# A change to a kernel

A Trainium2 kernel in raw Bass. Each change is traced through the code before it is run; then its result is given, and at the end why.

## The inputs

From the reference program:

~~~python
D_MODEL = 1024
BATCH = 1
SEQ = 1024
DEPTH = 1
N_MEM = 256
HEAD_DIM = 64
MIX_WIDTH = D_MODEL
NSA_HEADS = (MIX_WIDTH // 2) // HEAD_DIM
NSA_KV_GROUPS = 2
NSA_HPG = NSA_HEADS // NSA_KV_GROUPS
NSA_WIDTH = NSA_HEADS * HEAD_DIM
NSA_KV_WIDTH = NSA_KV_GROUPS * HEAD_DIM
CMP_BLOCK = 32
CMP_STRIDE = 16
CMP_HIDDEN = 2 * HEAD_DIM
SEL_BLOCK = 64
SEL_TOPK = 8
WINDOW = 512
Q_BLOCK = 128
RET_HEADS = (MIX_WIDTH - NSA_WIDTH) // HEAD_DIM
RET_WIDTH = RET_HEADS * HEAD_DIM
RET_CHUNK = 128
ROPE_BASE = 10000.0
PROJ_WIDTH = NSA_WIDTH + 6 * NSA_KV_WIDTH + 3 * NSA_HEADS + 4 * RET_WIDTH
PROJ_SPLIT_POINTS = (NSA_WIDTH, NSA_WIDTH + 6 * NSA_KV_WIDTH,
                     NSA_WIDTH + 6 * NSA_KV_WIDTH + 3 * NSA_HEADS)
MEM_HEADS = 4
MEM_WIDTH = MEM_HEADS * HEAD_DIM
N_GROUPS = 4
EXPERTS_PER_GROUP = 8
N_EXPERTS = N_GROUPS * EXPERTS_PER_GROUP
TOP_K_IN_GROUP = 2
EXPERT_FF = D_MODEL // 4
MOE_BLOCK = 128
EPS = 1e-6
NEG_INF = -1e30
FORCE_SCORE = 1e9
~~~

The reference program's inputs, by name, type and shape:

~~~text
x: float32 [1, 1024, 1024]
mem: float32 [1, 256, 1024]
mix_norm: float32 [1, 1024]
w_in: float32 [1, 1024, 3352]
nsa_q_norm: float32 [1, 64]
nsa_kcmp_norm: float32 [1, 64]
nsa_ksel_norm: float32 [1, 64]
nsa_kwin_norm: float32 [1, 64]
cmp_pos_k: float32 [1, 32, 64]
cmp_pos_v: float32 [1, 32, 64]
cmp_k_w1: float32 [1, 2048, 128]
cmp_k_w2: float32 [1, 128, 64]
cmp_v_w1: float32 [1, 2048, 128]
cmp_v_w2: float32 [1, 128, 64]
nsa_out_norm: float32 [1, 512]
ret_out_norm: float32 [1, 512]
w_out: float32 [1, 1024, 1024]
mem_x_norm: float32 [1, 1024]
mem_kv_norm: float32 [1, 1024]
mem_wq: float32 [1, 1024, 256]
mem_wkv: float32 [1, 1024, 512]
mem_q_norm: float32 [1, 64]
mem_k_norm: float32 [1, 64]
mem_wo: float32 [1, 256, 1024]
ffn_norm: float32 [1, 1024]
router_group_w: float32 [1, 1024, 4]
router_group_b: float32 [1, 4]
router_expert_w: float32 [1, 4, 1024, 8]
router_expert_b: float32 [1, 4, 8]
exp_w_gate: float32 [1, 32, 1024, 256]
exp_w_up: float32 [1, 32, 1024, 256]
exp_w_down: float32 [1, 32, 256, 1024]
~~~

## The kernel

This version passes the check below. Parts that the changes do not touch are left out, as marked.

~~~python
from contextlib import ExitStack
import numpy as np
# ... lines 3 to 8 stand in the diff
ACT = mybir.ActivationFunctionType
AX = mybir.AxisListType
P = 128
D = 1024
S = 1024
KT = D // P
NT = S // P
HD = 64
NH = 8
NG = 2
HPG = NH // NG
# ... lines 20 to 38 left out
    at, places = 0, {}
# ... lines 40 to 48 left out
class Chain:
    def __init__(self, eng, sem, base=0):
        self.eng, self.sem, self.base, self.n = eng, sem, base, 0
    def __call__(self, ins):
        ins.then_inc(self.sem, 1)
        self.n += 1
        self.eng.wait_ge(self.sem, self.base + self.n)
class Memory:
    def __init__(self):
        self.taken = []
def phase_semaphores(nc, m):
    def take(name):
        m.taken.append(nc.alloc_semaphore(name=name))
# ... lines 62 to 65 left out
def heads(ap, n=NH):
    return ap.rearrange("p (h d) -> p h d", h=n)
def phase_project(nc, m, io):
    with ExitStack() as st:
        sem = phase_semaphores(nc, m)
        sb = lambda n, s, d=F32: st.enter_context(nc.sbuf_tensor(n, s, d))
        ps = lambda n: st.enter_context(nc.psum_tensor(n, [P, 512], F32))
# ... lines 73 to 77 left out
        raw = sb("raw", [P, 7, 512])
        rq, rk, t1, t2 = [sb(n, [P, 512]) for n in "rq rk t1 t2".split()]
        yc, qn = t2, rq
        rqT = sb("rqT", [P, 4, P])
        rkT = sb("rkT", [P, 4, P])
# ... lines 83 to 88 stand in the diff
        ssx = sb("ssx", [P, 1])
        stat = sb("stat", [P, 16])
        pw = sb("pw", [P, 16])
        ystat = sb("ystat", [P, 16])
        ypw = sb("ypw", [P, 8])
        tp = [ps("tp0"), ps("tp1")]
        pj = [ps("pj0"), ps("pj1")]
        inn = [ps("in0"), ps("in1")]
# ... lines 97 to 103 stand in the diff
            n = CHUNKS[c][1]
            w[c] = m.arena[:, at:at + KT * n].rearrange("p (k n) -> p k n", k=KT)
            at += KT * n
        NCH = 20
        xv = io["x"].rearrange("(t p) d -> t p d", p=P)
        rv = io["rope"].rearrange("(t p) n -> t p n", p=P)
        ocv = m.oc_d.rearrange("(t p) d -> t p d", p=P)
# ... lines 111 to 114 left out
        with nc.Block() as block:
            @block.sync
            def _(sp):
# ... lines 118 to 131 left out
                def body(i, last):
# ... lines 133 to 137 left out
                    sp.wait_ge(s["evac"], 7 * i + (5 if last else 7))
                    sp.dma_start(m.q_d[i], qT[:]).then_inc(s["qout"], 16)
                    sp.wait_ge(s["out"], i + 1)
                    sp.dma_start(ocv[i, :, 512:1024], sg[:]).then_inc(s["oout"], 16)
# ... lines 142 to 148 left out
                sp.wait_ge(s["qout"], 16 * NT)
                sp.wait_ge(s["oout"], 16 * NT)
            @block.scalar
            def _(act):
# ... lines 153 to 156 left out
                def turn_x(u):
                    for h in range(2):
                        act.wait_ge(s["turned"], u + h + 1)
                        nc.scalar.activation(xT[:, 4 * h:4 * h + 4, :],
                                             tp[h][:].rearrange("p (k q) -> p k q", k=4),
                                             ACT.Copy).then_inc(s["evac"], 1)
                def evac(i, c):
# ... lines 164 to 166 left out
                    nc.scalar.activation(raw[:, c, 0:n], src[:, 0:n], ACT.Copy).then_inc(s["raw"], 1)
                def body(i, last):
# ... lines 169 to 173 left out
                    for n, dst in enumerate((rqT, rkT)):
                        act.wait_ge(s["turned"], u + n + 1)
                        nc.scalar.activation(dst[:], tp[n][:].rearrange("p (k q) -> p k q", k=4),
                                             ACT.Copy).then_inc(s["evac"], 1)
                        evac(i, RV + n)
                    evac(i, KV1)
                    evac(i, KV2)
                    evac(i, RG)
# ... lines 182 to 185 left out
                    nc.scalar.activation(m.gate[:, bass.ts(i, 24)], raw[:, KV2, 256:280], ACT.Sigmoid)
                    act.wait_ge(s["oout"], 16 * i)
                    nc.scalar.activation(sg[:], raw[:, RG, :], ACT.Sigmoid).then_inc(s["sig"], 1)
                    act.wait_ge(s["turned"], u + 3)
                    act.wait_ge(s["qout"], 16 * i)
                    nc.scalar.activation(qT[:], tp[0][:], ACT.Copy, scale=m.qgain[:]).then_inc(s["evac"], 1)
# ... lines 192 to 203 stand in the diff
                act.wait_ge(s["qgain"], 1)
                tiles(act, body)
            @block.gpsimd
            def _(pool):
                def root_x(i):
                    pool.wait_ge(s["xms"], i + 1)
                    nc.gpsimd.tensor_tensor(pw[:, 12:13], stat[:, 12:13], m.mhalf[:, 0:1], ALU.pow).then_inc(s["xrs"], 1)
                def body(i, last):
                    if not last:
                        root_x(i + 1)
                    pool.wait_ge(s["raw"], 7 * i + 6)
                    nc.gpsimd.tensor_copy(m.vs[:, bass.ts(i, P)], raw[:, KV1, 384:512])
                    nc.gpsimd.tensor_copy(m.vw[:, bass.ts(i, P)], raw[:, KV2, 128:256])
                    pool.wait_ge(s["ms"], i + 1)
# ... lines 218 to 223 stand in the diff
            def _(dve):
                def rotate(done, src, dst, cos, sin, last_sem):
                    v = src.rearrange("p (h a d) -> p h a d", h=NH, a=2)
                    o = dst[:].rearrange("p (h a d) -> p h a d", h=NH, a=2)
                    a = t1[:].rearrange("p (h a d) -> p h a d", h=NH, a=2)
                    b = t2[:].rearrange("p (h a d) -> p h a d", h=NH, a=2)
                    c = rope[:, cos, :].rearrange("p (h o d) -> p h o d", h=NH, o=1)
                    sn = rope[:, sin, :].rearrange("p (h o d) -> p h o d", h=NH, o=1)
                    done(nc.vector.tensor_tensor(a, v, bc(c, [P, NH, 2, 32]), ALU.mult))
                    done(nc.vector.tensor_tensor(b, v, bc(sn, [P, NH, 2, 32]), ALU.mult))
                    done(nc.vector.tensor_tensor(o[:, :, 0], a[:, :, 0], b[:, :, 1], ALU.subtract))
# ... lines 235 to 239 left out
                def body(i, last):
                    done = Chain(dve, s["chain"], 4 + NCH * i)
                    if not last:
                        dve.wait_ge(s["sq"], i + 2)
                        nc.vector.tensor_scalar(stat[:, 12:13], ssx[:], 1.0 / D, EPS, ALU.mult,
                                                ALU.add).then_inc(s["xms"], 1)
# ... lines 246 to 258 left out
                    if not last:
                        dve.wait_ge(s["xrs"], i + 2)
# ... lines 261 to 263 left out
                    done(nc.vector.tensor_reduce(stat[:, 0:8], heads(t1[:]), AX.X, ALU.add))
                    done(nc.vector.tensor_tensor(t1[:, 0:128], raw[:, KV1, 256:384], raw[:, KV1, 256:384], ALU.mult))
                    done(nc.vector.tensor_tensor(t1[:, 128:256], raw[:, KV2, 0:128], raw[:, KV2, 0:128], ALU.mult))
                    done(nc.vector.tensor_reduce(stat[:, 8:12], heads(t1[:, 0:256], 4), AX.X, ALU.add))
                    nc.vector.tensor_scalar(stat[:, 0:12], stat[:, 0:12], 1.0 / HD, EPS, ALU.mult,
                                            ALU.add).then_inc(s["ms"], 1)
# ... lines 270 to 275 stand in the diff
                                                    bc(pw[:, 8 + 2 * b:10 + 2 * b].unsqueeze(2), [P, NG, HD]),
                                                    ALU.mult).then_inc(s["qn"], 1)
                    dve.wait_ge(s["qn"], 5 * i + 5)
                    dve.wait_ge(s["y"], i + 1)
                    dve.wait_ge(s["upd"], i + 1)
# ... lines 281 to 284 left out
                    done(nc.vector.tensor_reduce(ystat[:, 0:8], heads(yp[:]), AX.X, ALU.add))
                    done(nc.vector.tensor_scalar(ystat[:, 8:16], ystat[:, 0:8], 1.0 / HD, None, ALU.mult))
                    done(nc.vector.tensor_tensor(heads(yc[:]), heads(yp[:]),
                                                 bc(ystat[:, 8:16].unsqueeze(2), [P, NH, HD]), ALU.subtract))
                    done(nc.vector.tensor_tensor(t1[:], yc[:], yc[:], ALU.mult))
                    done(nc.vector.tensor_reduce(ystat[:, 0:8], heads(t1[:]), AX.X, ALU.add))
                    nc.vector.tensor_scalar(ystat[:, 0:8], ystat[:, 0:8], 1.0 / HD, EPS, ALU.mult,
                                            ALU.add).then_inc(s["yms"], 1)
                    dve.wait_ge(s["sig"], i + 1)
# ... lines 294 to 296 left out
                    dve.wait_ge(s["yrs"], i + 1)
# ... lines 298 to 309 left out
                nc.vector.tensor_scalar(stat[:, 12:13], ssx[:], 1.0 / D, EPS, ALU.mult, ALU.add).then_inc(s["xms"], 1)
                dve.wait_ge(s["xrs"], 1)
# ... lines 312 to 314 left out
                nc.vector.tensor_scalar(m.mqgain[:], m.gcol[:, 3:4], HD ** -0.5, None, ALU.mult).then_inc(s["qgain"], 1)
                tiles(dve, body)
            @block.tensor
            def _(pe):
                def turn(bank, pieces):
                    for k, p in enumerate(pieces):
                        last = nc.tensor.transpose(tp[bank][:, k * P:(k + 1) * P], p, m.c("ident"))
                    last.then_inc(s["turned"], 1)
                def turn_x(i, u, first=False):
                    pe.wait_ge(s["xs"], i + 1)
                    for h in range(2):
                        if not first:
                            pe.wait_ge(s["evac"], u + h - 1)
                        turn(h, [xs[:, (4 * h + k) * P:(4 * h + k + 1) * P] for k in range(4)])
                def project(i, c):
# ... lines 330 to 333 left out
                    dst = inn[0] if c == RG else pj[c % 2]
# ... lines 335 to 338 left out
                def body(i, last_tile):
# ... lines 340 to 343 left out
                    pe.wait_ge(s["evac"], u)
# ... lines 345 to 349 left out
                    pe.wait_ge(s["evac"], u + 2)
# ... lines 351 to 393 left out
def phase_keys(nc, m, io):
    T = 2
    with ExitStack() as st:
        sem = phase_semaphores(nc, m)
        sb = lambda n, s, d=F32: st.enter_context(nc.sbuf_tensor(n, s, d))
        ps = lambda n: st.enter_context(nc.psum_tensor(n, [P, 512], F32))
# ... lines 400 to 407 left out
        spare = m.arena[:, 2 * m.slot_size:]
# ... lines 409 to 419 left out
        tp = [ps("mtp0"), ps("mtp1")]
# ... lines 421 to 424 left out
        with nc.Block() as block:
# ... lines 426 to 481 left out
                nc.gpsimd.tensor_tensor(pw[0:NCR], stat[0:NCR], m.mhalf[0:NCR, 0:2], ALU.pow).then_inc(s["rs"], 1)
            @block.vector
            def _(dve):
# ... lines 485 to 507 left out
                nc.vector.memset(m.kmT[:], 0.0).then_inc(s["cleared"], 1)
# ... lines 509 to 539 left out
                nc.vector.tensor_scalar(stat[0:NCR], stat[0:NCR], 1.0 / HD, EPS, ALU.mult, ALU.add).then_inc(s["ms"], 1)
# ... lines 541 to 543 left out
                dve.wait_ge(s["rs"], 1)
                for dup in range(2):
                    nc.vector.tensor_tensor(kn[0:NCR, :, dup, :], kc[0:NCR],
                                            bc(pw[0:NCR].unsqueeze(2), [NCR, NG, HD]), ALU.mult).then_inc(s["kn"], 1)
            @block.tensor
            def _(pe):
# ... lines 550 to 559 left out
                for n in range(4):
                    t, h = divmod(n, 2)
                    pe.wait_ge(s["normed"], t + 1)
                    if n >= 2:
                        pe.wait_ge(s["evac"], n - 1)
# ... lines 565 to 567 left out
                    last.then_inc(s["turned"], 1)
                pe.wait_ge(s["wkv_in"], 16)
                pe.wait_ge(s["evac"], 4)
# ... lines 571 to 577 left out
                for t in range(T):
# ... lines 579 to 581 left out
                    last.then_inc(s["turned"], 1)
# ... lines 583 to 598 left out
def phase_select(nc, m, io):
    with ExitStack() as st:
        sem = phase_semaphores(nc, m)
        sb = lambda n, s, d=F32: st.enter_context(nc.sbuf_tensor(n, s, d))
        ps = lambda n: st.enter_context(nc.psum_tensor(n, [P, 512], F32))
        qT = sb("sq", [P, NT, 512])
        sc = [sb(f"ssc{b}", [P, 512]) for b in range(2)]
        pT = [sb(f"spT{b}", [P, 4, P]) for b in range(2)]
# ... lines 607 to 619 stand in the diff
        with nc.Block() as block:
            @block.sync
            def _(sp):
                for i in range(NT):
                    sp.dma_start(qT[:, i, :], m.q_d[i]).then_inc(qs[i], 16)
# ... lines 625 to 630 stand in the diff
                    pe.wait_ge(qs[i], 16)
                    if i >= 2:
                        pe.wait_ge(s["expd"], i - 1)
                    for a in range(4):
                        at = slice(a * P, (a + 1) * P)
                        nc.tensor.matmul(sp_[i % 2][:, at], qT[:, i, at], m.kcT[:, a // 2].rearrange("p a c -> p (a c)"),
# ... lines 637 to 640 left out
                    last.then_inc(s["scored"], 1)
                def outputs(i):
                    pe.wait_ge(s["probs"], i + 1)
                    if i >= 2:
                        pe.wait_ge(s["evac"], i - 1)
# ... lines 646 to 648 left out
                    last.then_inc(s["turned"], 1)
                    pe.wait_ge(s["evac"], i + 1)
                    if i >= 2:
                        pe.wait_ge(s["taken"], i - 1)
# ... lines 653 to 655 left out
                    last.then_inc(s["outed"], 1)
                    if i >= first_sel:
                        n = i - first_sel
                        if n:
                            pe.wait_ge(s["impt"], n)
# ... lines 661 to 663 left out
                        last.then_inc(s["imped"], 1)
                def unchosen(n):
                    pe.wait_ge(s["notsel"], n + 1)
                    if n:
                        pe.wait_ge(s["nevac"], n)
                    for g in range(NG):
                        last = nc.tensor.transpose(nt[0:NSEL, g * P:(g + 1) * P], notsel[:, g, :], m.c("ident"))
                    last.then_inc(s["nturned"], 1)
# ... lines 672 to 681 left out
            def _(act):
                def exponentials(i):
                    act.wait_ge(s["nmax"], i + 1)
                    if i >= 2:
                        act.wait_ge(s["turned"], i - 1)
                        act.wait_ge(s["probs"], i - 1)
# ... lines 688 to 691 left out
                    last.then_inc(s["expd"], 1)
                def unchosen(n):
                    act.wait_ge(s["nturned"], n + 1)
                    nc.scalar.activation(m.notselT[0:NSEL, n], nt[0:NSEL, 0:NG * P].rearrange("p (g q) -> p g q", g=NG),
                                         ACT.Copy).then_inc(s["nevac"], 1)
                act.wait_ge(s["cleared"], 1)
                exponentials(0)
                for i in range(NT):
                    if i + 1 < NT:
                        exponentials(i + 1)
                    act.wait_ge(s["turned"], i + 1)
                    if i >= 2:
                        act.wait_ge(s["outed"], i - 1)
# ... lines 705 to 711 stand in the diff
            @block.vector
            def _(dve):
                done = Chain(dve, s["chain"])
                def maximum(i):
                    dve.wait_ge(s["scored"], i + 1)
                    nc.vector.tensor_reduce(mx[i % 2][:], heads(sp_[i % 2][:]), AX.X, ALU.max,
                                            negate=True).then_inc(s["nmax"], 1)
                def finish(i):
                    dve.wait_ge(s["expd"], i + 1)
                    b, d = heads(sc[i % 2][:]), den[i % 2]
                    if i == 0:
                        done(nc.vector.tensor_tensor(b, b, bc(m.c("cmask")[:, 0:NC].unsqueeze(1), [P, NH, NC]), ALU.mult))
# ... lines 724 to 726 left out
                    nc.vector.tensor_tensor(b, b, bc(d[:].unsqueeze(2), [P, NH, NC]), ALU.mult).then_inc(s["probs"], 1)
                def choose(i):
                    n = i - first_sel
                    dve.wait_ge(s["imped"], n + 1)
                    if n:
                        dve.wait_ge(s["nturned"], n)
                    a = m.c("impa")[:, i * NSEL:(i + 1) * NSEL].unsqueeze(1)
                    b = m.c("impb")[:, i * NSEL:(i + 1) * NSEL].unsqueeze(1)
                    nc.vector.tensor_tensor(imp[:], im[:, 0:NG * NSEL].rearrange("p (g j) -> p g j", g=NG),
                                            bc(a, [P, NG, NSEL]), ALU.mult).then_inc(s["impt"], 1)
                    dve.wait_ge(s["impt"], n + 1)
# ... lines 738 to 742 left out
                    nc.vector.tensor_scalar(notsel[:], notsel[:], TAKEN, None, ALU.not_equal).then_inc(s["notsel"], 1)
                nc.vector.memset(m.notselT[:], 0.0).then_inc(s["cleared"], 1)
# ... lines 745 to 752 left out
def attention_units():
    for i in range(NT):
        for h in range(NH):
            yield i, h, 0, 0, i + 1
            yield i, h, 1, max(0, i - 4), min(i + 1, 5)
def phase_attend(nc, m, io):
    units = list(attention_units())
# ... lines 760 to 766 stand in the diff
        den = [sb(f"aden{b}", [P, 2 * NH]) for b in range(2)]
        w = [sb(f"aw{b}", [P, 3 * NH]) for b in range(2)]
        t1, t2, out = [m.tail[:, k * 512:(k + 1) * 512] for k in range(3)]
        stat, pw = sb("astat", [P, 8]), sb("apw", [P, 8])
        sc = [st.enter_context(nc.psum_tensor(f"asc{b}", [P, S], F32)) for b in range(2)]
# ... lines 772 to 779 stand in the diff
            first_piece.append(first_piece[-1] + len(p))
        ocv = m.oc_d.rearrange("(t p) d -> t p d", p=P)
        U = len(units)
        PER = 2 * NH
# ... lines 784 to 807 stand in the diff
            def _(pe):
# ... lines 809 to 820 stand in the diff
                        marks = []
                        if not branch and i >= m.first_sel:
                            marks.append((c, m_, m.notselT[:, i - m.first_sel, g, :],
                                          m.eselb[:, c * P:(c + m_) * P]))
                        if branch and i >= 4 and c == 0:
# ... lines 826 to 834 stand in the diff
                    last.then_inc(s["scored"], 1)
                def turn(u):
                    pe.wait_ge(s["expd"], u + 1)
                    for j, (k, n) in enumerate(pieces[u]):
                        f = first_piece[u] + j
                        if f >= 2:
                            pe.wait_ge((s["evac0"], s["evac1"])[f % 2], f // 2)
                        for b in range(n):
                            last = nc.tensor.transpose(tp[f % 2][:, b * P:(b + 1) * P],
                                                       probs[u % 2][:, (k + b) * P:(k + b + 1) * P], m.c("ident"))
                        last.then_inc(s["turned"], 1)
                def values(u):
                    i, h, branch, k0, n = units[u]
# ... lines 848 to 850 left out
                    pe.wait_ge(s["evac0"], (f + 1) // 2)
                    pe.wait_ge(s["evac1"], f // 2)
                    if h == 0 and i:
                        pe.wait_ge(s["read"], 2 * i)
# ... lines 855 to 858 left out
                    last.then_inc(s["valued"], 1)
# ... lines 860 to 866 left out
            def evacuate(eng, copy, u, parity, sem_):
                for j, (k, n) in enumerate(pieces[u]):
                    f = first_piece[u] + j
                    if f % 2 == parity:
                        eng.wait_ge(s["turned"], f + 1)
                        if u >= 2:
                            eng.wait_ge(s["valued"], u - 1)
                        copy(pT[u % 2][:, k:k + n, :],
                             tp[f % 2][:, 0:n * P].rearrange("p (k q) -> p k q", k=n)).then_inc(sem_, 1)
            @block.scalar
            def _(act):
                def softmax(u):
                    i, h, branch, k0, n = units[u]
                    act.wait_ge(s["nmax"], u + 1)
                    if u >= 2:
                        act.wait_ge(s["turned"], first_piece[u - 1])
                    if h == 0 and i >= 2:
                        act.wait_ge(s["rs"], i - 1)
                    nc.scalar.activation(probs[u % 2][:, 0:n * P], sc[u % 2][:, 0:n * P], ACT.Exp,
                                         bias=nmax[:, u % 4:u % 4 + 1],
                                         accum_out=den[i % 2][:, branch * NH + h:branch * NH + h + 1]).then_inc(s["expd"], 1)
                for u in range(U + 2):
                    if u < U:
                        softmax(u)
                    if u >= 2:
# ... lines 892 to 898 stand in the diff
            def _(dve):
                done = Chain(dve, s["chain"])
                def maximum(u):
                    n = units[u][4]
                    dve.wait_ge(s["scored"], u + 1)
                    nc.vector.tensor_reduce(nmax[:, u % 4:u % 4 + 1], sc[u % 2][:, 0:n * P], AX.X, ALU.max,
                                            negate=True).then_inc(s["nmax"], 1)
                def gates(i):
                    b = i % 2
                    g3 = m.gate[:, i * 24:(i + 1) * 24].rearrange("p (h c) -> p c h", c=3)
                    dve.wait_ge(s["valued"], PER * (i + 1))
# ... lines 910 to 913 left out
                    nc.vector.tensor_tensor(heads(t1[:]), heads(ov[0][:]), bc(w[b][:, 0:8].unsqueeze(2), [P, NH, HD]),
                                            ALU.mult).then_inc(s["read"], 1)
                    nc.vector.tensor_tensor(heads(t2[:]), heads(ov[1][:]), bc(w[b][:, 8:16].unsqueeze(2), [P, NH, HD]),
                                            ALU.mult).then_inc(s["read"], 1)
                STEPS = 6
                def finish(i, step):
                    b = i % 2
                    g3 = m.gate[:, i * 24:(i + 1) * 24].rearrange("p (h c) -> p c h", c=3)
                    if step == 1:
                        dve.wait_ge(s["read"], 2 * i + 2)
# ... lines 924 to 930 stand in the diff
                        done(nc.vector.tensor_tensor(t2[:], t1[:], t1[:], ALU.mult))
                    elif step == 4:
                        done(nc.vector.tensor_reduce(stat[:], heads(t2[:]), AX.X, ALU.add))
                        nc.vector.tensor_scalar(stat[:], stat[:], 1.0 / HD, EPS, ALU.mult,
                                                ALU.add).then_inc(s["ms"], 1)
                    elif step == 5:
                        dve.wait_ge(s["rs"], i + 1)
                        done(nc.vector.tensor_tensor(heads(t1[:]), heads(t1[:]), bc(pw[:].unsqueeze(2), [P, NH, HD]),
                                                     ALU.mult))
                    else:
                        if i:
# ... lines 942 to 949 stand in the diff
                    if 2 <= u < U + 2:
                        evacuate(dve, lambda o, a: nc.vector.tensor_copy(o, a), u - 2, 1, s["evac1"])
                    i, since = divmod(u - 2, PER)
                    if i >= 1 and since == 0:
# ... lines 954 to 959 left out
def phase_mix(nc, m, io):
# ... lines 961 to 966 left out
    with ExitStack() as st:
        sem = phase_semaphores(nc, m)
        sb = lambda n, s, d=F32: st.enter_context(nc.sbuf_tensor(n, s, d))
        ps = lambda n, w=512: st.enter_context(nc.psum_tensor(n, [P, w], F32))
# ... lines 971 to 977 left out
        qraw, qn, q2, om = [sb("x" + n, [P, 256]) for n in "qraw qn q2 om".split()]
# ... lines 979 to 982 left out
        tp = [ps("xtp0"), ps("xtp1")]
        pj = [ps("xpj0"), ps("xpj1")]
        qb, ov = ps("xqb"), ps("xov")
        s = {n: sem("x_" + n) for n in (
            "w_in turned evac mmA mmB mmC mmD mmE mmF x1 x2 sqA sqE msA msE msB rsA rsE rsB h1 h3 h3out qraw qn nmax "
            "expd om lg chain late_in").split()}
        o_in = [sem("x_o0"), sem("x_o1")]
        ocv = m.oc_d.rearrange("(t p) d -> t p d", p=P)
        xv = io["x"].rearrange("(t p) d -> t p d", p=P)
        hv = m.h_d.rearrange("(t p) d -> t p d", p=P)
        with nc.Block() as block:
            @block.sync
            def _(sp):
                def load(t):
                    if t >= 2:
                        sp.wait_ge(s["turned"], use["A", t - 2] + 2)
                    sp.dma_start(o[t % 2][:], ocv[t]).then_inc(o_in[t % 2], 16)
# ... lines 1000 to 1021 left out
            def _(pe):
                def turn(X, t):
# ... lines 1024 to 1033 left out
                    for j in range(TURNS[X]):
                        if f + j >= 2:
                            pe.wait_ge(s["evac"], f + j - 1)
# ... lines 1037 to 1039 left out
                        last.then_inc(s["turned"], 1)
# ... lines 1041 to 1045 left out
                def product(X, t):
                    pe.wait_ge(s["evac"], use[X, t] + TURNS[X])
                    if X in "AE":
# ... lines 1049 to 1053 left out
                        w, kt = (m.w_out, KT) if X == "A" else (m.wo, 2)
# ... lines 1055 to 1092 left out
            def _(act):
                counts = dict(A=(s["mmA"], 2), B=(s["mmB"], 1), C=(s["mmC"], 1), D=(s["mmD"], 1), E=(s["mmE"], 2), F=(s["mmF"], 1))
                def evac(X, t):
# ... lines 1096 to 1126 left out
            def _(pool):
                for step in steps:
                    for X, t in step:
                        if X in "ABE":
                            ms, rs, a, b, n = dict(A=(s["msA"], s["rsA"], msA, rsA, 1), B=(s["msB"], s["rsB"], stq, pwq, 4),
# ... lines 1132 to 1183 left out
                        nc.vector.tensor_reduce(nm[:], heads(sc[:], MH), AX.X, ALU.max, negate=True).then_inc(s["nmax"], 1)
# ... lines 1185 to 1216 left out
def phase_route(nc, m, io):
    with ExitStack() as st:
        sem = phase_semaphores(nc, m)
        sb = lambda n, s, d=F32: st.enter_context(nc.sbuf_tensor(n, s, d))
        ps = lambda n, w=512: st.enter_context(nc.psum_tensor(n, [P, w], F32))
# ... lines 1222 to 1224 left out
        both = sb("rboth", [P, NT, NE])
# ... lines 1226 to 1237 left out
        with nc.Block() as block:
# ... lines 1239 to 1248 left out
                nc.tensor.matmul(pp[:, 0:256], m.c("before"), rows, start=True, stop=True)
# ... lines 1250 to 1257 left out
            def _(dve):
                done = Chain(dve, s["chain"])
                tt, ts, red = nc.vector.tensor_tensor, nc.vector.tensor_scalar, nc.vector.tensor_reduce
# ... lines 1261 to 1325 left out
def phase_experts(nc, m, io):
    with ExitStack() as st:
        sem = phase_semaphores(nc, m)
        sb = lambda n, s, d=F32: st.enter_context(nc.sbuf_tensor(n, s, d))
        ps = lambda n, w=512: st.enter_context(nc.psum_tensor(n, [P, w], F32))
# ... lines 1331 to 1338 left out
        tp = [ps("etp0"), ps("etp1")]
# ... lines 1340 to 1345 left out
        kept = [sem("e_k0"), sem("e_k1")]
# ... lines 1347 to 1349 left out
        with nc.Block() as block:
            @block.sync
            def _(sp):
                last_round = rounds(sp)
                def store(b, k):
                    sp.wait_ge(s["y0"], 4 * b + k + 1)
                    sp.wait_ge(s["y1"], 4 * b + k + 1)
                    sp.dma_start(yv[4 * b + k], y[k % 2][:]).then_inc(kept[k % 2], 16)
# ... lines 1358 to 1478 left out
def phase_combine(nc, m, io, out):
    with ExitStack() as st:
        sem = phase_semaphores(nc, m)
        y = [st.enter_context(nc.sbuf_tensor(f"gy{b}", [P, D], F32)) for b in range(4)]
        idx = st.enter_context(nc.sbuf_tensor("gidx", [P, 2, NT], I32))
        got = [sem(f"g_g{b}") for b in range(4)]
        added, summed, gone, ready = sem("g_added"), sem("g_sum"), sem("g_out"), sem("g_idx")
        with nc.Block() as block:
            @block.gpsimd
            def _(pool):
                pool.wait_ge(ready, 1)
                for n in range(2 * NT):
# ... lines 1491 to 1493 left out
                    nc.gpsimd.indirect_dma_start(y[n % 4][:], None, m.y_d,
                                                 bass.IndirectOffsetOnAxis(idx[:, k, t:t + 1], 0)).then_inc(got[n % 4], 16)
# ... lines 1496 to 1512 left out
def build(nc, io, out):
    with ExitStack() as st:
        sb = lambda n, s, d=F32: st.enter_context(nc.sbuf_tensor(n, s, d))
        sem = lambda n: st.enter_context(nc.semaphore(n))
        m = Memory()
        dram = lambda n, s: nc.dram_tensor(n, s, F32, kind="Internal").ap()
        m.q_d = dram("q_d", [NT, P, 512])
        m.oc_d = dram("oc_d", [S, D])
# ... lines 1521 to 1526 left out
        m.qgain, m.mqgain = sb("qgain", [P, 1]), sb("mqgain", [P, 1])
        m.kmT, m.vm = sb("kmT", [P, 2, 2, NMEM]), sb("vm", [P, 2, 256])
        m.w1_in, m.w2_in = [sem("w1_k_in"), sem("w1_v_in")], sem("w2_in")
        m.w_out_in = sem("w_out_in")
        m.w_sem = [sem(f"w_sem{k}") for k in range(SLOTS)]
# ... lines 1532 to 1542 left out
        upper = m.arena[:, 2 * W:4 * W]
        m.tail = m.arena[:, 4 * W:]
        m.w1 = m.arena[:, KT * (PROJ - 1024):KT * (PROJ - 1024) + CB * P].rearrange("p (a n) -> p a n", a=2)
        m.w_out = upper[:, 0:KT * D].rearrange("p (k n) -> p k n", k=KT)
        m.wq = upper[:, KT * D:KT * D + KT * 256].rearrange("p (k n) -> p k n", k=KT)
# ... lines 1548 to 1554 stand in the diff
            phase_project(nc, m, io)
            m.middle = ab("middle", [P, NMIDDLE])
            m.gout = ab("gout", [P, 512])
            m.identb, m.causalb, m.windowb = [ab(n, [P, P], BF16) for n in "identb causalb windowb".split()]
            m.eselb = ab("eselb", [P, S], BF16)
# ... lines 1560 to 1566 stand in the diff
        nc.clear_and_free_semaphores(m.taken)
        m.taken = []
        nc.all_engine_barrier()
        m.late = sb("late", [P, NLATE])
        m.x1 = sb("x1", [P, NT, D])
# ... lines 1572 to 1583 left out
    at = lambda n: slice(EARLY[n][0], EARLY[n][0] + EARLY[n][1])
# ... lines 1585 to 1594 left out
    at = lambda n: slice(MIDDLE[n][0], MIDDLE[n][0] + MIDDLE[n][1])
# ... lines 1596 to 1617 left out
    at = lambda n: slice(LATE[n][0], LATE[n][0] + LATE[n][1])
# ... lines 1619 to 1629 left out
def rope_tables():
    half = HD // 2
# ... lines 1632 to 1672 left out
~~~

## The check

Each version is built for the chip and then run in the instruction-level simulator with its race detector on. The run must end, and the outputs must be finite and agree with the reference within bounds. A version can fail by a data race, a semaphore race, a deadlock, NaN or inf, wrong values, a read of memory that it has not written, or a refusal by the build. The simulator fills memory that was never written with NaN and refuses most reads of bytes that still belong to an earlier tile.

## Change 1, to the kernel above

~~~diff
--- before.py
+++ after.py
@@ -3,6 +3,7 @@
 import concourse.bass as bass
 from concourse import mybir
 F32 = mybir.dt.float32
+F32R = mybir.dt.float32r
 BF16 = mybir.dt.bfloat16
 I32 = mybir.dt.int32
 ALU = mybir.AluOpType
@@ -83,6 +84,7 @@
         inT = sb("inT", [P, NH, P])
         qT = sb("qT", [P, 512])
         kd = sb("kd", [P, 2, NG, 2, HD])
+        kt = kd[:].rearrange("p b g a d -> p b g (a d)")
         state = sb("state", [P, 4, P])
         gret = sb("gret", [P, 512])
         sg = sb("sg", [P, 512])
@@ -97,7 +99,7 @@
         yp, sp_ = ps("yp"), ps("stp")
         s = {n: sem("p_" + n) for n in (
             "const_in gret_in x_in rope_in sq xs turned evac proj raw roped inner masked outer ready2 upd y "
-            "ms rs qn yms yrs sig qout out oout chain qgain xms xrs").split()}
+            "ms rs qn yms yrs sig qout out oout chain qgain xms xrs split").split()}
         w_in_sem = [sem(f"w_in{c}") for c in range(7)]
         w, at = {}, 0
         for c in (RV, Q, KV1, KV2, RG, RQ, RK):
@@ -192,12 +194,10 @@
                     act.wait_ge(s["turned"], u + 4)
                     nc.scalar.activation(m.kcvcT[:, :, bass.ts(i, P)],
                                          tp[1][:, 0:256].rearrange("p (a q) -> p a q", a=2), ACT.Copy)
-                    nc.scalar.activation(m.ksT[:, :, bass.ts(i, P)],
-                                         tp[1][:, 256:512].rearrange("p (a q) -> p a q", a=2), ACT.Copy,
+                    nc.scalar.activation(kt[:, 0], tp[1][:, 256:512].rearrange("p (a q) -> p a q", a=2), ACT.Copy,
                                          scale=m.gcol[:, 1:2]).then_inc(s["evac"], 1)
                     act.wait_ge(s["turned"], u + 5)
-                    nc.scalar.activation(m.kwT[:, :, bass.ts(i, P)],
-                                         tp[0][:, 0:256].rearrange("p (a q) -> p a q", a=2), ACT.Copy,
+                    nc.scalar.activation(kt[:, 1], tp[0][:, 0:256].rearrange("p (a q) -> p a q", a=2), ACT.Copy,
                                          scale=m.gcol[:, 2:3]).then_inc(s["evac"], 1)
                 square(0)
                 turn_x(0)
@@ -218,6 +218,13 @@
                     nc.gpsimd.tensor_tensor(pw[:, 0:12], stat[:, 0:12], m.mhalf[:, 0:12], ALU.pow).then_inc(s["rs"], 1)
                     pool.wait_ge(s["yms"], i + 1)
                     nc.gpsimd.tensor_tensor(ypw[:], ystat[:, 0:8], m.mhalf[:, 0:8], ALU.pow).then_inc(s["yrs"], 1)
+                    pool.wait_ge(s["evac"], 2 + 7 * i + (5 if last else 7))
+                    for b, t in enumerate((m.ksT, m.kwT)):
+                        nc.gpsimd.tensor_copy(t[:, :, bass.ts(i, P)], kt[:, b]).then_inc(s["split"], 1)
+                        pool.wait_ge(s["split"], 4 * i + 2 * b + 1)
+                        nc.gpsimd.tensor_tensor(t[HD:P, :, bass.ts(i, P)], kt[HD:P, b], t[HD:P, :, bass.ts(i, P)],
+                                                ALU.subtract).then_inc(s["split"], 1)
+                        pool.wait_ge(s["split"], 4 * i + 2 * b + 2)
                 root_x(0)
                 tiles(pool, body)
             @block.vector
@@ -270,6 +277,7 @@
                     dve.wait_ge(s["rs"], i + 1)
                     nc.vector.tensor_tensor(heads(qn[:]), heads(raw[:, Q, :]),
                                             bc(pw[:, 0:8].unsqueeze(2), [P, NH, HD]), ALU.mult).then_inc(s["qn"], 1)
+                    dve.wait_ge(s["split"], 4 * i)
                     for b, (c, at) in enumerate(((KV1, 256), (KV2, 0))):
                         for dup in range(2):
                             nc.vector.tensor_tensor(kd[:, b, :, dup, :], heads(raw[:, c, at:at + 128], 2),
@@ -607,13 +615,14 @@
         mx, den = [[sb(f"s{n}{b}", [P, NH]) for b in range(2)] for n in ("mx", "den")]
         imp = sb("simp", [P, NG, NSEL])
         top = sb("stop", [P, NG, 8])
+        ocmp = [sb(f"socmp{b}", [P, 512]) for b in range(2)]
         notsel = sb("snot", [P, NG, NSEL])
         sp_ = [ps("ssp0"), ps("ssp1")]
         tp = [ps("stp0"), ps("stp1")]
         oc = [ps("soc0"), ps("soc1")]
         im, nt = ps("simp_"), ps("snt")
         s = {n: sem("s_" + n) for n in (
-            "q_in scored nmax expd probs turned evac outed taken imped impt notsel nturned nevac chain cleared").split()}
+            "q_in scored nmax expd probs turned evac outed taken imped impt notsel nturned nevac chain cleared kept").split()}
         qs = [sem(f"s_q{i}") for i in range(NT)]
         first_sel = (8 * 64) // P
         m.first_sel = first_sel
@@ -625,6 +634,12 @@
                 sp.dma_start(m.w_out, io["w_out"].rearrange("(k p) n -> p k n", p=P)).then_inc(m.w_out_in, 16)
                 sp.dma_start(m.wq, io["mem_wq"].rearrange("(k p) n -> p k n", p=P)).then_inc(m.w_out_in, 16)
                 sp.dma_start(m.wo, io["mem_wo"].rearrange("(k p) n -> p k n", p=P)).then_inc(m.w_out_in, 16)
+                for i in range(NT):
+                    sp.wait_ge(s["taken"], i + 1)
+                    if i:
+                        sp.wait_ge(s["kept"], 16 * i)
+                    sp.dma_start(m.oc_d[i * P:(i + 1) * P, 0:512], ocmp[i % 2][:]).then_inc(s["kept"], 16)
+                sp.wait_ge(s["kept"], 16 * NT)
             @block.tensor
             def _(pe):
                 def scores(i):
@@ -705,7 +720,9 @@
                     nc.scalar.activation(pT[i % 2][:], tp[i % 2][:].rearrange("p (k q) -> p k q", k=4),
                                          ACT.Copy).then_inc(s["evac"], 1)
                     act.wait_ge(s["outed"], i + 1)
-                    nc.scalar.activation(m.ocmp[:, i, :], oc[i % 2][:], ACT.Copy).then_inc(s["taken"], 1)
+                    if i >= 2:
+                        act.wait_ge(s["kept"], 16 * (i - 1))
+                    nc.scalar.activation(ocmp[i % 2][:], oc[i % 2][:], ACT.Copy).then_inc(s["taken"], 1)
                     if i > first_sel:
                         unchosen(i - 1 - first_sel)
                 unchosen(NT - 1 - first_sel)
@@ -760,7 +777,9 @@
     with ExitStack() as st:
         sem = phase_semaphores(nc, m)
         sb = lambda n, s, d=F32: st.enter_context(nc.sbuf_tensor(n, s, d))
-        qT = [sb(f"aq{b}", [P, 4, 2, P]) for b in range(2)]
+        qT = sb("aq", [P, 4, 2, P])
+        qhi, qlo = [[sb(f"aq{n}{b}", [P, NH, P], F32R) for b in range(2)] for n in ("hi", "lo")]
+        ocmp = [sb(f"aoc{b}", [P, 512]) for b in range(2)]
         probs = [sb(f"ap{b}", [P, S]) for b in range(2)]
         pT = [sb(f"apT{b}", [P, NT, P]) for b in range(2)]
         nmax = sb("anm", [P, 4])
@@ -772,8 +791,8 @@
         tp = [st.enter_context(nc.psum_tensor(f"atp{b}", [P, 512], F32)) for b in range(2)]
         ov = [st.enter_context(nc.psum_tensor(f"aov{b}", [P, 512], F32)) for b in range(2)]
         s = {n: sem("a_" + n) for n in (
-            "scored nmax expd turned evac0 evac1 valued read ms rs out oout chain cleared spare").split()}
-        q_in = [sem("a_q0"), sem("a_q1")]
+            "scored nmax expd turned evac0 evac1 valued read ms rs out oout chain q_in qsplit spare").split()}
+        oc_in = [sem("a_oc0"), sem("a_oc1")]
         pieces = [[(k, min(4, n - k)) for k in range(0, n, 4)] for _, _, _, _, n in units]
         first_piece = [0]
         for p in pieces:
@@ -784,24 +803,27 @@
         with nc.Block() as block:
             @block.sync
             def _(sp):
-                sp.wait_ge(s["cleared"], 2)
+                def store(i):
+                    sp.wait_ge(s["out"], i + 1)
+                    sp.dma_start(ocv[i, :, 0:512], out[:]).then_inc(s["oout"], 16)
                 for i in range(NT):
+                    if i:
+                        sp.wait_ge(s["qsplit"], 2 * i)
+                    for parity in range(2):
+                        for half in range(2):
+                            sp.dma_start(qT[HD * half:HD * half + HD, :, parity, :],
+                                         m.q_d[i, HD * parity:HD * parity + HD, :].rearrange("p (a q) -> p a q", a=4)
+                                         ).then_inc(s["q_in"], 16)
                     if i >= 2:
-                        sp.wait_ge(s["scored"], PER * (i - 1))
-                    for half in range(2):
-                        r = slice(HD * half, HD * half + HD)
-                        sp.dma_start(qT[i % 2][r, :, half, :],
-                                     m.q_d[i, r, :].rearrange("p (a q) -> p a q", a=4)).then_inc(q_in[i % 2], 16)
+                        store(i - 2)
+                    sp.dma_start(ocmp[i % 2][:], ocv[i, :, 0:512]).then_inc(oc_in[i % 2], 16)
                     if i == 1:
                         sp.wait_ge(m.w_out_in, 48)
                         spare = m.y_d.rearrange("(b k p) d -> b p k d", p=P, k=KT)
                         for b in range(NE // KT, MAXI // KT):
                             sp.dma_start(spare[b], m.w_out).then_inc(s["spare"], 16)
-                    if i:
-                        sp.wait_ge(s["out"], i)
-                        sp.dma_start(ocv[i - 1, :, 0:512], out[:]).then_inc(s["oout"], 16)
-                sp.wait_ge(s["out"], NT)
-                sp.dma_start(ocv[NT - 1, :, 0:512], out[:]).then_inc(s["oout"], 16)
+                store(NT - 2)
+                store(NT - 1)
                 sp.wait_ge(s["oout"], 16 * NT)
                 sp.wait_ge(s["spare"], 32)
             @block.tensor
@@ -809,12 +831,11 @@
                 def scores(u):
                     i, h, branch, k0, n = units[u]
                     if u % PER == 0:
-                        pe.wait_ge(q_in[i % 2], 32 * (i // 2 + 1))
+                        pe.wait_ge(s["qsplit"], 2 * (i + 1))
                     if u >= 2:
                         pe.wait_ge(s["expd"], u - 1)
                     g = h // HPG
                     kT = m.kwT if branch else m.ksT
-                    q = qT[i % 2][:, h // 2, h % 2, :]
                     dst = sc[u % 2]
                     for c in range(0, n, 4):
                         m_ = min(4, n - c)
@@ -826,9 +847,10 @@
                             marks.append((0, 1, m.identb[:], m.windowb[:]))
                         if c <= n - 1 < c + m_:
                             marks.append((n - 1, 1, m.identb[:], m.causalb[:]))
-                        last = nc.tensor.matmul(dst[:, c * P:(c + m_) * P], q,
-                                                kT[:, g, (k0 + c) * P:(k0 + c + m_) * P],
-                                                start=True, stop=not marks)
+                        keys = kT[:, g, (k0 + c) * P:(k0 + c + m_) * P]
+                        nc.tensor.matmul(dst[:, c * P:(c + m_) * P], qhi[i % 2][:, h, :], keys, start=True, stop=False)
+                        last = nc.tensor.matmul(dst[:, c * P:(c + m_) * P], qlo[i % 2][:, h, :], keys,
+                                                start=False, stop=not marks)
                         for j, (at, w_, a, b) in enumerate(marks):
                             last = nc.tensor.matmul(dst[:, at * P:(at + w_) * P], a, b, start=False,
                                                     stop=j == len(marks) - 1)
@@ -892,7 +914,19 @@
                         evacuate(act, lambda o, a: nc.scalar.activation(o, a, ACT.Copy), u - 2, 0, s["evac0"])
             @block.gpsimd
             def _(pool):
+                def split(i):
+                    pool.wait_ge(s["q_in"], 64 * (i + 1))
+                    if i >= 2:
+                        pool.wait_ge(s["scored"], PER * (i - 1))
+                    q = qT[:].rearrange("p a b q -> p (a b) q")
+                    nc.gpsimd.tensor_copy(qhi[i % 2][:], q).then_inc(s["qsplit"], 1)
+                    pool.wait_ge(s["qsplit"], 2 * i + 1)
+                    nc.gpsimd.tensor_tensor(qlo[i % 2][:], q, qhi[i % 2][:], ALU.subtract).then_inc(s["qsplit"], 1)
+                split(0)
+                split(1)
                 for i in range(NT):
+                    if i + 2 < NT:
+                        split(i + 2)
                     pool.wait_ge(s["ms"], i + 1)
                     nc.gpsimd.tensor_tensor(pw[:], stat[:], m.mhalf[:, 0:8], ALU.pow).then_inc(s["rs"], 1)
             @block.vector
@@ -924,7 +958,8 @@
                         done(nc.vector.tensor_tensor(t1[:], t1[:], t2[:], ALU.add))
                         done(nc.vector.tensor_copy(w[b][:, 16:24], g3[:, 0, :]))
                     elif step == 2:
-                        done(nc.vector.tensor_tensor(heads(t2[:]), heads(m.ocmp[:, i, :]),
+                        dve.wait_ge(oc_in[b], 16 * (i // 2 + 1))
+                        done(nc.vector.tensor_tensor(heads(t2[:]), heads(ocmp[b][:]),
                                                      bc(w[b][:, 16:24].unsqueeze(2), [P, NH, HD]), ALU.mult))
                         done(nc.vector.tensor_tensor(t1[:], t1[:], t2[:], ALU.add))
                     elif step == 3:
@@ -942,8 +977,6 @@
                             dve.wait_ge(s["oout"], 16 * i)
                         nc.vector.tensor_tensor(out[:], t1[:], m.gout[:], ALU.mult).then_inc(s["out"], 1)
                         dve.wait_ge(s["out"], i + 1)
-                for b in range(2):
-                    nc.vector.memset(qT[b][:], 0.0).then_inc(s["cleared"], 1)
                 for u in range(U + 3 + STEPS):
                     if u < U:
                         maximum(u)
@@ -1548,7 +1581,8 @@
         m.wo = upper[:, KT * D + KT * 256:KT * D + KT * 256 + 2 * D].rearrange("p (k n) -> p k n", k=2)
         with ExitStack() as st2:
             ab = lambda n, s, d=F32: st2.enter_context(nc.sbuf_tensor(n, s, d))
-            m.kcvcT, m.ksT, m.kwT = [ab(n, [P, 2, S]) for n in "kcvcT ksT kwT".split()]
+            m.kcvcT = ab("kcvcT", [P, 2, S])
+            m.ksT, m.kwT = ab("ksT", [P, NG, S], F32R), ab("kwT", [P, NG, S], F32R)
             m.vs, m.vw = ab("vs", [P, S]), ab("vw", [P, S])
             m.gate = ab("gate", [P, NT * 24])
             m.w2, m.pos = ab("cw2", [P, 2, HD]), ab("cpos", [P, 2, CB])
@@ -1560,7 +1594,6 @@
             m.cbiasb = ab("cbiasb", [P, NT * NC], BF16)
             m.kcT, m.vc = ab("kcT", [P, NG, 2, NC]), ab("vc", [P, NG, 2, HD])
             phase_keys(nc, m, io)
-            m.ocmp = ab("ocmp", [P, NT, 512])
             m.notselT = ab("notselT", [P, NT // 2, NG, P], BF16)
             phase_select(nc, m, io)
             phase_attend(nc, m, io)
~~~

### Trace

1. The diff, hunk by hunk.
- Header: `F32R` name added.
- Project: `kt` is a view of `kd` as [P, b, g, 128]; semaphore `split` added; ACT now evacuates the two normalized key transposes into `kt` instead of `m.ksT`/`m.kwT`; GpSimd copies `kt` into those tensors and subtracts on partitions 64–127; DVE waits `split` before writing `kd`.
- Select: two `ocmp` tiles [P,512], semaphore `kept`, an SP loop storing them to `oc_d[:, 0:512]`; ACT waits `kept`.
- Attend: one `qT`, `qhi`/`qlo` pairs in F32R, two `ocmp` tiles, semaphores `q_in`, `qsplit`, `oc_in`; `cleared` and its memsets go; SP loop reordered; two matmuls per score piece; `split(i)` on GpSimd; `oc_in` wait in step 2.
- Build: `ksT`, `kwT` become F32R; `m.ocmp` goes.

2. Does ACT overwrite `kd` while PE still reads it? `kt[:, 0]` is written after `turned` u+4, the count for the turn that filled `tp[1][:, 256:512]`; `kt[:, 1]` follows u+5, for `tp[0][:, 0:256]`. Each count comes from the last transpose of its turn, and TensorE matmuls complete in program order, so the transposes of that half have read it. Halves b=0 and b=1 are disjoint bytes. The `turn` calls for `kd` are left out; the bank contents fix which turn is which.

3. Is the GpSimd wait `2 + 7 * i + (5 if last else 7)` the right count? The prologue `turn_x(0)` gives 2. A body gives `rqT`, `rkT`, `qT`, the ks and kw evacuations, 5, plus 2 for the next `turn_x` when not last. Tile 0 ends at 9, tile 3 at 30, tile 7 at 2+49+5 = 56. The SP wait for `qT`, `7 * i + (5 if last else 7)`, is 2 below each, and `qT` is third from the end. So the wait passes only after the kw evacuation, the last one.

4. `split` values. Tile 0: copy 1, wait 1, subtract 2, wait 2; b=1: copy 3, wait 3, subtract 4, wait 4. Tile 7 ends at 32. DVE waits `4 * i` before tile i writes `kd`: 0 for tile 0, 12 for tile 3, 28 for tile 7, exactly all reads of the earlier tile. ACT's writes to `kt` are ordered too, since GpSimd waited on `evac` first. The subtract reads partitions its own cores wrote and also waits on the copy's semaphore, which meets the Trainium skill's warning in GPSIMD Engine Reference that consecutive Pool instructions are no barrier.

5. Can the added GpSimd wait stop the loop? It stands after `rs` and `yrs` of tile i, so DVE can end body i. ACT's evacuations need `qn`, `oout` 16·i and `qout` 16·i, all from tile i or before, and the next tile's `xs`, which needs `xrs` i+2 delivered by `root_x(i + 1)` at the top of the same GpSimd body. DVE in body i+1 then merely waits longer for its `xrs`. Parts of the PE body are left out, but ACT's in-order kw evacuation belongs to body i, and no printed wait ahead of it needs DVE's body i+1.

6. Values. `kd` carries each key twice, so `kt` rows 0–63 and 64–127 both hold k. After the copy rows 0–63 hold rounded k; after the subtract rows 64–127 hold k minus rounded k. All three operands of the subtract start at partition 64. Every column of both tensors is written over the 8 tiles. GpSimd touches no PSUM here, as `kt` is SBUF.

7. Select. ACT tile 0 and 1 write `ocmp[0]`, `ocmp[1]` freely; tile 2 waits `kept` 16, tile 7 waits 96, stores 0..5 done, which frees buffer 1 from tile 5. SP waits `taken` i+1 and `kept` 16·i before each store, so one store is in flight and the counts are unambiguous. SP depends on ACT for tile i, ACT on stores up to i−2: no cycle. `sp.wait_ge(s["kept"], 16 * NT)` finishes DRAM before attend loads it.

8. Attend q loads. Four DMAs of 16 make 64 per tile; GpSimd waits `64 * (i + 1)`. Could a later tile's early engine increments fill the count? SP waits `qsplit` 2·i before tile i's loads, and split(i−1) ends at 2i, which itself waited for 64·i. So tiles do not overlap. The four destinations cover both partition halves, all four a and both parities: every byte of `qT` is written, so the removed memset leaves no gap. Rows of head 2a+parity lie in both halves; the view `p (a b) q` gives index 2a+b = h.

9. The score is then q·rounded k from the upper half plus q·remainder from the lower, with q itself as hi plus lo: the full product to well beyond a single rounded pass. Pieces span at most 512 fp32 columns, one bank; only the hi matmul has `start=True`, and lo and marks accumulate. `scored` is raised by the last of them.

10. Buffer reuse: split(i) writes `qhi[i % 2]` after `scored` 16·(i−1), all units of tile i−2. PE waits `qsplit` 2·(i+1); split(i+1)'s increments cannot arrive early, since its loads wait on 2·(i+1).

11. Does the new order of SP, GpSimd and DVE lock? GpSimd does split(0), split(1), then split(2), which needs `q_in` 192 and `scored` 16. SP loads q2 after `qsplit` 4 and before `store(0)`, so split(2) is served; `ms` 1 follows, then `rs`, `out` 1, `store(0)`. Tile 3: q3 is loaded after `store(0)` and before `store(1)`; split(3) needs `scored` 32, reached without tile 3. Last: split(7) runs in loop 5, q7 precedes `store(5)`; `store(6)` and `store(7)` follow the loop. DVE's `oout` 16·i wants `store(i-1)`, which wants only `out` i and split(i). No cycle results.

12. `ocmp` in attend: tile i+2 is loaded after `store(i)` waited `out` i+1, later than step 2 of tile i on DVE, whose `done` chain waits. `oc_in` values 16, 16, 32, … 64 match `16 * (i // 2 + 1)`. The store to the same `ocv` rows follows the load through `out`.

13. Space in attend per partition: before, 2·4096 for `qT` plus 16384 for `m.ocmp` = 24576. After, 4096 + 4·4096 + 2·2048 = 24576. Select shrinks. Three more semaphores are held in this span.

14. Legality: both operands of the new matmuls are F32R and every F32R byte is written by a GpSimd instruction with F32R output. The mix of F32 and F32R inputs on GpSimd is a case on which the Trainium skill does not say; it remains the residual build risk, as does the exact F32R rounding.

15. Weighing: no ordering, count, coverage or space fault was found. The riskiest new access is ACT writing transposes back over `kd`, closed by the `turned` waits ahead of it and `dve.wait_ge(s["split"], 4 * i)` behind it. A pass is the expected result, with an F32R rule of the builder as the main remaining doubt.

Verdict before the run: it passes the check (chance of passing: 84 in 100).

### Result

The version passed the check.

## Why change 1 passed

A near version failed with a data race:

~~~text
RaceCondition: Serialization hazard (Pool instruction with Q7 core 0 reading SBUF partitions 64-79 then Pool instruction with Q7 core 4 reading SBUF partitions 64-79): the earlier instruction is Pool instruction #13 and engine Pool is only synchronized with Pool instructions through #12 when the current instruction issues; two Q7 cores both reading, or both writing, the same 16 SBUF partitions at the same time can corrupt data and hang the Pool engine (seen on trn2 hardware). Make the Pool engine wait for the earlier instruction's completion before it issues the current one.
Earlier instruction:
[cut]
~~~

From that version to this one:

~~~diff
--- before.py
+++ after.py
@@ -225,4 +225,5 @@
                         nc.gpsimd.tensor_tensor(t[HD:P, :, bass.ts(i, P)], kt[HD:P, b], t[HD:P, :, bass.ts(i, P)],
                                                 ALU.subtract).then_inc(s["split"], 1)
+                        pool.wait_ge(s["split"], 4 * i + 2 * b + 2)
                 root_x(0)
                 tiles(pool, body)
~~~

The place most easily broken is the GpSimd split of `kt` into `m.ksT` and `m.kwT`. Each copy `t[:, :, bass.ts(i, P)], kt[:, b]` starts at partition 0, so core 4 serves partitions 64–79. Each subtract takes `kt[HD:P, b]` and starts at 64, so core 0 serves those same partitions. The message states the deciding rule: two Q7 cores reading, or both writing, the same 16 partitions at once can corrupt data and hang the engine, and the Pool engine must wait for the earlier instruction. The Trainium skill's GPSIMD Engine Reference adds that consecutive Pool instructions are no barrier between cores.

Every change of start partition here is closed by a wait. Copy to subtract has `4 * i + 2 * b + 1`; subtract to the next Pool instruction has `4 * i + 2 * b + 2`, giving 2 and 4 in tile 0.

The near version lacks only the second wait. Its message has core 0 and then core 4 reading partitions 64–79, the order subtract, then an instruction starting at 0. The pair is likely the b=0 subtract of tile 0 and the b=1 copy, which follows directly; the message does not name them. The effect on a chip was not run.

The trace in hindsight. The forecast was right. Step 4 decided it by counting the `split` waits, 2 and 4 in tile 0 and 32 at the end of tile 7, which recount correctly. One statement there is false: "The subtract reads partitions its own cores wrote". Core 4 wrote partitions 64–79 in the copy, and core 0 reads them in the subtract, because cores are counted from the operand's start partition. The step listed the wait after the subtract but never said what it prevents, and step 15 named the `kd` write-back as the riskiest access instead. The result settles step 14's doubt for this build: the F32 with F32R mix on GpSimd is accepted and the values stay within bounds. Steps 2 and 5 rest partly on left-out PE lines.

To carry over. When a change adds GpSimd compute instructions whose operands start at different partitions, recount which core serves each 16 partitions from each start, and check for a completion wait at every switch, including the one after the last offset instruction.
